# A change to a kernel

A Trainium2 kernel in Tile. Each change is traced through the code before it is run; then its result is given, and at the end why.

## The inputs

From the reference program:

~~~python
D_MODEL = 1024
BATCH = 1
SEQ = 512
DEPTH = 1
D_MIX = D_MODEL
HEAD_SIZE = 64
RWKV_DIM = D_MIX // 2
RWKV_HEADS = RWKV_DIM // HEAD_SIZE
POOL_DIM = D_MIX - RWKV_DIM
POOL_WINDOWS = (2, 4, 8, 16)
POOL_GROUPS = len(POOL_WINDOWS)
POOL_GROUP_DIM = POOL_DIM // POOL_GROUPS
DECAY_LORA = max(32, int(round(1.8 * D_MODEL ** 0.5 / 32)) * 32)
AAA_LORA = max(32, int(round(1.8 * D_MODEL ** 0.5 / 32)) * 32)
GATE_LORA = max(32, int(round(0.6 * D_MODEL ** 0.8 / 32)) * 32)
N_DIR = 2
RWKV_IN = 3 * RWKV_DIM + N_DIR * DECAY_LORA + N_DIR * AAA_LORA + GATE_LORA
D_IN = RWKV_IN + POOL_DIM
RWKV_SPLITS = (RWKV_DIM, 2 * RWKV_DIM, 3 * RWKV_DIM,
               3 * RWKV_DIM + N_DIR * DECAY_LORA,
               3 * RWKV_DIM + N_DIR * DECAY_LORA + N_DIR * AAA_LORA)
GN_EPS = 64e-5
RMS_EPS = 1e-5
N_KEYS = 128
N_EXPERTS = N_KEYS * N_KEYS
PEER_HEADS = 8
PEER_TOPK = 16
PEER_QDIM = 256
PEER_KHALF = PEER_QDIM // 2
PEER_BLOCK = 128
CHUNK = 64
N_PREV_CHUNKS = 8
def setup_inputs(seed=0):
    out = dict(first_inputs(seed))
    for name, value in second_inputs(seed + 1).items():
        if name != "x":
            out[name + "_2"] = value
    return out
def setup_inputs(seed=0):
    import zlib
    import numpy as np
    out = dict(_drawn_inputs(seed))
    spreads = {}
    factors = {'k_k': 3.299,
     'ln_x_w': 3.224,
     'ln_x_b': 3.119,
     'n1_g_2': 5.155,
     'n2_g_2': 5.327,
     'rel_bias_2': 4.732,
     'n3_g_2': 7.283,
     'nf_g_2': 2.781}
    for name, (base, spread) in spreads.items():
        noise = np.random.default_rng([zlib.crc32(name.encode()), seed]).standard_normal(out[name].shape)
        drawn = base * np.exp(spread * noise) if base else spread * noise
        out[name] = __import__('jax').numpy.asarray(drawn.astype(out[name].dtype))
    for name, factor in factors.items():
        out[name] = (out[name] * factor).astype(out[name].dtype)
    return out
~~~

## The kernel

This version passes the check below. Parts that the changes do not touch are left out, as marked.

~~~python
import math
from contextlib import ExitStack
import concourse.bass as bass
import concourse.tile as tile
from concourse import mybir
from concourse._compat import with_exitstack
F32 = mybir.dt.float32
F32R = mybir.dt.float32r
I32 = mybir.dt.int32
U32 = mybir.dt.uint32
AF = mybir.ActivationFunctionType
ALU = mybir.AluOpType
AX = mybir.AxisListType
PSUM = bass.MemoryType.PSUM
T = 512
D = 1024
KD = 8
NH = 8
CH = 64
LAM = math.exp(-0.5)
VEC = [
    ("norm1_w", 8), ("norm2_w", 8), ("norm_f_w", 8), ("n1_g_2", 8), ("n2_g_2", 8), ("n3_g_2", 8),
# ... lines 23 to 25 left out
VOFF = {}
# ... lines 27 to 30 left out
NVEC = _o
C_BO, C_CEN, C_MX, C_ML, C_RSF, C_I2, C_E32, C_M16, C_IND = 0, 128, 256, 384, 448, 960, 1024, 1056, 1088
NCST = 1090
def flip(ap):
    dims = [list(q) for q in ap.ap]
    step, n = dims[-1]
    dims[-1] = [-step, n]
    return bass.AP(tensor=ap.tensor, offset=ap.offset + step * (n - 1), ap=dims)
@with_exitstack
def tile_two_blocks(ctx: ExitStack, tc: tile.TileContext, a: dict, out: bass.AP):
    nc = tc.nc
    V, S, G, PE = nc.vector, nc.scalar, nc.gpsimd, nc.tensor
    def mk(c, name, bufs, space=None, side=None):
        kw = dict(space=space) if space is not None else {}
        return c.enter_context(tc.tile_pool(name=name, bufs=bufs, side=side, reuse_waits="tile", **kw))
    const = mk(ctx, "const", 1)
    ident = const.tile([128, 128], F32, name="ident")
    vec = const.tile([128, NVEC], F32, name="vec")
    nc.sync.dma_start(vec, a["vec"])
    ones = const.tile([128, 128], F32, name="ones")
    table = const.tile([128, 1], F32, name="table")
    V.memset(ones, 1.0)
    def vv(name, j):
        o = VOFF[name] + j
        return vec[:, o:o + 1]
    def split_r(hi, lo, src, eng):
        S.activation(hi, src, AF.Copy)
        eng.tensor_sub(lo, src, hi)
    nb = mk(ctx, "nb", 2)
    def scaled_split(hi, lo, x, g, eng=None):
        S.activation(hi, x, AF.Copy, scale=g)
        (eng or V).scalar_tensor_tensor(lo, x, g, hi, op0=ALU.mult, op1=ALU.subtract)
    def add_squares(acc, pool, tag, x, k, scale=1.0, bufs=None, eng=None):
        if k == 0:
            S.activation(acc, x, AF.Square, scale=scale)
            return
        sq = pool.tile([128, D if bufs else T], F32, tag=tag, name="sq", bufs=bufs)[:, :T]
        S.activation(sq, x, AF.Square, scale=scale)
        (eng or V).tensor_add(acc, acc, sq)
    def total(ps, *accs):
        for t in range(4):
            for n, acc in enumerate(accs):
                PE.matmul(ps[:, t:t + 1], acc[:, t * 128:(t + 1) * 128], ones[:, 0:1], start=n == 0,
                          stop=n == len(accs) - 1)
        return ps
    def inv_rms(ps, eps, mean=1.0 / D):
        ms = nb.tile([128, 4], F32, tag="ms", name="ms")
        V.tensor_scalar(ms, ps[:, :4], mean, eps, op0=ALU.mult, op1=ALU.add)
        S.activation(ms, ms, AF.Sqrt)
        rs = nb.tile([128, 4], F32, tag="rs", name="rs", bufs=3)
        V.reciprocal(rs, ms)
        return rs
    def spread(ps, rs, pool):
        for t in range(4):
            PE.matmul(ps[:, t * 128:(t + 1) * 128], rs[:, t:t + 1].to_broadcast([128, 128]), ident,
                      start=True, stop=True)
        rb = pool.tile([128, T], F32, tag="rb", name="rb")
        S.activation(rb, ps, AF.Copy)
        return rb
    class Lin:
        def __init__(self, pool, w, kd, loeng=None, bufs=3, rbufs=None, part=KD, k0=0):
            self.pool, self.w, self.kd, self.loeng, self.bufs = pool, w, kd, loeng or G, bufs
            self.rbufs, self.part, self.k0 = rbufs or bufs, part, k0
            self.parts = [(k, min(part, kd - k)) for k in range(0, kd, part)]
            self.ready = {}
        def load(self, *fs):
            for p, f in [(p, f) for p in range(len(self.parts)) for f in fs]:
                k0, n = self.parts[p]
                raw = self.pool.tile([128, self.part, 128], F32, tag="wraw", name="wraw", bufs=self.rbufs)
                nc.sync.dma_start(raw[:, :n], self.w[f, :, self.k0 + k0:self.k0 + k0 + n, :])
                hi = self.pool.tile([128, self.part, 128], F32R, tag="whi", name="whi", bufs=self.bufs)
                lo = self.pool.tile([128, self.part, 128], F32R, tag="wlo", name="wlo", bufs=self.bufs)
                split_r(hi[:, :n], lo[:, :n], raw[:, :n], self.loeng)
                self.ready[f, p] = (hi, lo)
        def mm(self, ps, f, xh, xl, m=128):
            if (f, 0) not in self.ready:
                self.load(f)
            n, last = 0, 3 * self.kd - 1
            for p, (k0, nk) in enumerate(self.parts):
                hi, lo = self.ready.pop((f, p))
                for w_, x_ in ((hi, xl), (lo, xh), (hi, xh)):
                    for k in range(nk):
                        PE.matmul(ps, w_[:, k, :m], x_[:, k0 + k, :], start=n == 0, stop=n == last)
                        n += 1
        def mm_rows(self, tiles, xh, xl):
            for _, f in tiles:
                if (f, 0) not in self.ready:
                    self.load(f)
            for p, (k0, nk) in enumerate(self.parts):
                got = [self.ready.pop((f, p)) for _, f in tiles]
                for k in range(nk):
                    for (ps, _), (hi, lo) in zip(tiles, got):
                        for n, (w_, x_) in enumerate(((hi, xl), (lo, xh), (hi, xh))):
                            PE.matmul(ps, w_[:, k, :], x_[:, k0 + k, :], start=k0 + k + n == 0,
                                      stop=k0 + k == self.kd - 1 and n == 2)
    dram = ctx.enter_context(tc.tile_pool(name="dram", bufs=1, space=bass.MemoryType.DRAM))
    xdram = a["xT"].rearrange("(k p) t -> p k t", p=128)
    x1_d = dram.tile([128, KD, T], F32, name="x1_d")
    cx1 = ctx.enter_context(ExitStack())
    with ExitStack() as c1:
        pooled_d = dram.tile([4, 128, T], F32, name="pooled_d")
        gate_d = dram.tile([4, 128, T], F32, name="gate_d")
        ppb = mk(c1, "ppb", 2, PSUM)
        ppf = mk(c1, "ppf", 2, PSUM)
        ppi = mk(c1, "ppi", 1, PSUM)
# ... lines 136 to 138 left out
        def psb(p=ppb):
            return p.tile([128, 512], F32, tag="ps", name="ps")
        cst = lw.tile([128, NCST], F32, name="cst")
        bones = cst[:, C_BO:C_BO + 128]
        ident2 = cst[:, C_I2:C_I2 + 64]
        lora = lw.tile([128, 2, T], F32, name="lora")
        mu = lw.tile([128, 16], F32, name="mu")
        V.tensor_add(mu, vec[:, VOFF["mu0"]:VOFF["mu0"] + 16], vec[:, VOFF["mu1"]:VOFF["mu1"] + 16])
        V.tensor_scalar(mu, mu, -1.0, 1.0, op0=ALU.mult, op1=ALU.add)
        oma = lw.tile([128, 4], F32, name="oma")
        V.tensor_scalar(oma, vec[:, VOFF["k_a"]:VOFF["k_a"] + 4], -1.0, 1.0, op0=ALU.mult, op1=ALU.add)
        nkk_ = lw.tile([128, 4], F32, name="nkk_")
# ... lines 151 to 155 left out
        hi = hp_.tile([128, KD, T], F32R, name="hi")
        lo = hp_.tile([128, KD, T], F32R, name="lo")
        pad = hp_.tile([128, T + 2], F32, name="pad")
# ... lines 159 to 162 left out
        with ExitStack() as c3:
            xp = mk(c3, "xp", 2)
            for k in range(KD):
                xk = xp.tile([128, T], F32, tag="xk", name="xk", bufs=4)
                nc.sync.dma_start(xk, xdram[:, k, :])
                if k == 0:
                    lin.load(*order[:2])
                    acc = xp.tile([128, T], F32, name="acc", bufs=1)
# ... lines 171 to 178 left out
        def shifted(ps, f, dst, m=128):
            V.tensor_mul(pad[:m, 1:T + 1], ps[:m, :], rb1[:m])
            S.activation(dst, pad[:m, 1:T + 1], AF.Copy, scale=mu[:m, f:f + 1])
            V.scalar_tensor_tensor(dst, pad[:m, 0:T], vv("mu0", f)[:m], dst, op0=ALU.mult, op1=ALU.add)
            V.scalar_tensor_tensor(dst, pad[:m, 2:T + 2], vv("mu1", f)[:m], dst, op0=ALU.mult, op1=ALU.add)
        sig = [tw.tile([m, T], F32, name=f"sig{m}") for m in (128, 32)]
        def gate():
            for i in range(4):
                gup = tw.tile([128, 2, 128], F32, tag="gup", name="gup", bufs=2)
                nc.sync.dma_start(gup[:, 0, :], a["g_up"][0:128, i * 128:(i + 1) * 128])
                nc.sync.dma_start(gup[:32, 1, :], a["g_up"][128:160, i * 128:(i + 1) * 128])
                pg = psb(ppw)
                PE.matmul(pg, gup[:, 0, :], sig[0], start=True, stop=False)
                PE.matmul(pg, gup[:32, 1, :], sig[1], start=False, stop=True)
                gt = tw.tile([128, T], F32, tag="sh", name="gt", bufs=2)
                S.activation(gt, pg, AF.Copy)
                nc.sync.dma_start(gate_d[i], gt)
        def pooling(g, ps):
            p = tw.tile([128, T + 32], F32, tag="pool0", name="pool0")
# ... lines 198 to 200 left out
            q = tw.tile([128, T + 32], F32, tag="pool1", name="pool1")
            q2 = tw.tile([128, T + 32], F32, tag="pool2", name="pool2")
# ... lines 203 to 207 left out
            ic = tw.tile([128, T], F32, tag="ic", name="ic")
# ... lines 209 to 212 left out
            pw = tw.tile([128, 128], F32, tag="pw", name="pw")
# ... lines 214 to 216 left out
            pl = tw.tile([128, T], F32, tag="sh", name="pl", bufs=2)
# ... lines 218 to 220 left out
        rkv_d = dram.tile([3, 3, 128, T], F32, name="rkv_d")
        def w_in(n):
# ... lines 223 to 230 left out
            if f < 12:
                n, i = "rkv"[f // 4], f % 4
                if i == 0:
                    t = rkv[n, i] = lw.tile([128, T], F32, tag=n, name=n, bufs=3 if n == "v" else 1)
                    shifted(ps, f, t)
                else:
                    t = tw.tile([128, T], F32, tag="sh", name="sh", bufs=2)
                    shifted(ps, f, t)
                    nc.sync.dma_start(rkv_d[f // 4, i - 1], t)
            elif f == 12:
                t = tw.tile([128, T], F32, tag="sh", name="sh", bufs=2)
# ... lines 242 to 245 left out
            elif f < 16:
                m = 128 if f == 14 else 32
                t = tw.tile([128, T], F32, tag="sh", name="sh", bufs=2)
# ... lines 249 to 255 left out
        tp = mk(c1, "tp2", 1)
        yt = {}
        Q = {}
        slots = [None] * 3
        def open_slots(n, side):
            c = c1.enter_context(ExitStack())
            slots[n] = (mk(c, f"slot{n}", 1, side=side), c)
        def c8(ap):
            return ap.rearrange("p (c t) -> p c t", t=64)
        def mm2(ps, w_, x_, start=True, stop=True):
            for j in (0, 64):
                PE.matmul(ps[j:j + 64], w_[j:j + 64], x_[j:j + 64], start=start, stop=stop, tile_position=(j, j))
        def c4(ps):
            return ps.rearrange("p (c t) -> p c t", t=128)
        mlow = cst[:, C_ML:C_ML + 64]
        mx = cst[:, C_MX:C_MX + 128]
        def head_scale(pp, sq, eps):
# ... lines 273 to 276 left out
            rs = tp.tile([128, 2, 8], F32, tag=f"rs{eps is None}", name="rs", bufs=2)
# ... lines 278 to 291 left out
        def front(i):
            pool = slots[i % 3][0]
            qd = Q[i] = {}
            if i:
                for q, n in enumerate("rkv"):
                    rkv[n, i] = lw.tile([128, T], F32, tag=n, name=n, bufs=3 if n == "v" else 1)
                    nc.sync.dma_start(rkv[n, i], rkv_d[q, i - 1])
            rT, kT, vT = rkv["r", i], rkv["k", i], rkv["v", i]
            wup = lw.tile([128, 4, 128], F32, tag="wup", name="wup", bufs=1)
            nc.sync.dma_start(wup, a["wa_up"][i])
            rbo = tp.tile([128, 128], F32, tag="rbo", name="rbo")
            G.tensor_scalar(rbo, bones, vv("r_k", i), None, op0=ALU.mult)
            sq = tp.tile([128, T], F32, tag="e2", name="sq")
            S.activation(sq, kT, AF.Square, scale=vv("k_k", i))
            nkk = tp.tile([128, T], F32, tag="nkk", name="nkk")
# ... lines 307 to 309 left out
            for d in range(2):
                for n, (tag, b) in enumerate((("sg", "w0"), ("at", "a0"))):
                    pz = psb(ppf)
                    PE.matmul(pz, wup[:, d * 2 + n, :], lora[:, n, :], start=True, stop=True)
                    t = tp.tile([128, T], F32, tag=tag, name=tag, bufs=2)
                    S.activation(t, flip(pz) if d else pz, AF.Sigmoid, bias=vv(b, d * 4 + i))
                    sga.append(t)
            gl = qd["gl"] = pool.tile([128, 2, 8, 128], F32, tag="gl", name="gl")
            rr = []
            for d in range(2):
                u = qd[d] = {}
                sg, at = sga[d * 2:d * 2 + 2]
                def fl(ap):
                    return flip(ap) if d else ap
                cs = tp.tile([128, T], F32, tag="e2", name="cs")
                V.tensor_tensor_scan(cs, cst[:, C_RSF:C_RSF + T], sg, 0.0, op0=ALU.mult, op1=ALU.add)
                en = tp.tile([128, T], F32, tag="e3", name="en")
                S.activation(en, cs, AF.Exp, scale=LAM)
                ex = tp.tile([128, 8, 65], F32, tag="e4", name="e4")
                G.memset(ex[:, :, 0:1], 1.0)
                S.activation(ex[:, :, 1:65], c8(cs), AF.Exp, scale=-LAM)
                za = tp.tile([128, 8, 64], F32, tag="za", name="za", bufs=2)
                V.tensor_mul(za, c8(fl(nkk)), ex[:, :, 0:64])
                rd = u["rd"] = pool.tile([128, 8, 128], F32, tag=f"rd{d}", name="rd")
# ... lines 334 to 336 left out
                kb = tp.tile([128, 8, 128], F32, tag="kb", name="kb")
                bt = tp.tile([128, T], F32, tag="bt", name="bt")
# ... lines 339 to 343 left out
                r_ = tp.tile([128, T], F32, tag="sg", name="r_", bufs=2)
                G.tensor_mul(r_, at, fl(rT))
                rr.append(r_)
                x_ = u["x"] = pool.tile([128, 8, 128], F32, tag=f"x{d}", name="x")
                kc = u["kc"] = pool.tile([128, 8, 128], F32, tag=f"kc{d}", name="kc")
                at_ = u["at"] = pool.tile([128, 8, 64], F32, tag=f"at{d}", name="at")
# ... lines 350 to 371 left out
            bon = qd["bon"] = tp.tile([128, T], F32, tag="bon", name="bon", bufs=3)
            V.tensor_mul(bon, pb, vT)
        def invert(i):
            qd = Q[i]
            lc = qd["gl"][:, :, :, 64:128]
            ld = inv.tile([128, 32, 32], F32, tag="ld", name="ld")
# ... lines 378 to 382 left out
            lr = inv.tile([128, 32, 32], F32, tag="lr", name="lr")
            V.transpose(lr.rearrange("p t s -> p s t"), ld.rearrange("p m s -> p s m"))
            lo16 = inv.tile([128, 16, 32], F32, tag="lo16", name="lo16")
            G.tensor_mul(lo16, ld[:, :16, :], mlo[:, None, :].to_broadcast([128, 16, 32]))
            tr = inv.tile([128, 32, 32], F32, tag="tr", name="tr")
            nc.sync.dma_start(tr.rearrange("p t s -> p (t s)"), a["eye32"])
            def blk(t_, r0, nr, c0, ncol, bc=None):
                dims = [list(q) for q in t_.ap]
                step = [32, 1]
                if bc == "r":
                    step[0] = 0
                if bc == "c":
                    step[1] = 0
                return bass.AP(tensor=t_.tensor, offset=t_.offset + r0 * 32 + c0,
                               ap=[dims[0], [16 * 33, 2], [step[0], nr], [step[1], ncol]])
            for n in range(15):
                nt, ns = 15 - n, n + 1
                tm = inv.tile([128, 128], F32, tag="tm", name="tm")
# ... lines 401 to 403 left out
            dt = inv.tile([128, 32, 32], F32, tag="ld", name="dt")
            V.transpose(dt.rearrange("p m t -> p t m"), tr)
            dn = inv.tile([128, 32, 32], F32, tag="lr", name="dn")
            V.transpose(dn.rearrange("p m s -> p s m"), tr.rearrange("p t s -> p s t"))
            th = qd["th"] = slots[i % 3][0].tile([128, 8, 2, 64], F32, tag="th", name="th")
            G.memset(th, 0.0)
            def m3(ps):
                return ps.rearrange("p (m s) -> p m s", s=32)
            def block(q, c0):
                return th[qsl[q], :, :, c0:c0 + 32].rearrange("p c d s -> p d c s")
# ... lines 414 to 418 left out
            p1 = inv.tile([128, 16, 32], F32, tag="lo16", name="p1")
# ... lines 420 to 427 left out
            tn = inv.tile([128, 2, 16, 32], F32, tag="tr", name="tn")
# ... lines 429 to 450 left out
        def solve(i):
# ... lines 452 to 455 left out
            vf = tp.tile([128, T], F32, tag="vf", name="vf")
# ... lines 457 to 487 left out
        def chain(i):
# ... lines 489 to 491 left out
            def out_(c, d, inter):
                n = 7 - c if d else c
                r_ = qd[d]["rd" if inter else "kc"][:, c, 0:64]
                mm2(po[:, n * 64:n * 64 + 64], th[:, c, d, :] if inter else qd["vt"][:, d, c, :],
                    flip(r_) if d else r_, start=not inter and c == 0 and d == 0, stop=inter and c == 7 and d == 1)
# ... lines 497 to 499 left out
            pzs = ppz.tile([128, 2, 2, 64], F32, tag="pz", name="pzs")
# ... lines 501 to 508 left out
        def back(i):
            qd = Q.pop(i)
            po = qd["po"]
            gt = tp.tile([128, T], F32, tag="gt", name="gt")
            nc.sync.dma_start(gt, gate_d[i])
            o = yt[i] = yb.tile([128, T], F32, tag="y", name="y") if i < 3 else tp.tile([128, T], F32, tag="nkk", name="y")
# ... lines 515 to 518 left out
            sq = tp.tile([128, T], F32, tag="vf", name="sq")
# ... lines 520 to 558 left out
        xt = xp.tile([128, KD, T], F32, name="xt")
# ... lines 560 to 562 left out
        def split2(k, src, xh, xl, eng):
            split_r(xh[:, k, :], xl[:, k, :], src, eng)
        def project(k0, n, xh, xl, done=False):
            lin = Lin(wp, a["w_out"], n, bufs=3, part=4, k0=k0)
            for f in range(KD):
                ps = psb(ppw)
                lin.mm(ps, f, xh, xl)
                V.tensor_add(xt[:, f, :], xt[:, f, :], ps)
                if done:
                    scaled_split(hu[:, f, :], lu[:, f, :], xt[:, f, :], vv("norm2_w", f))
                    add_squares(done, wp, "pd", xt[:, f, :], f)
        def operand():
            return [wp.tile([128, 4, T], F32R, tag=n, name=n) for n in ("ph", "pl")]
        ph, pl = operand()
        for k in range(4):
            t = wp.tile([128, T], F32, tag="pd", name="pd")
# ... lines 579 to 590 left out
        hu = xu.tile([128, KD, T], F32R, name="hu")
        lu = xu.tile([128, KD, T], F32R, name="lu")
        sums = wp.tile([128, T], F32, name="sums")
# ... lines 594 to 597 left out
    st_d = dram.tile([NS - LEAD, 128, ND], F32, name="st_d")
    gates_d = dram.tile([ND // TS, 128, 128, TS], F32, name="gates_d")
    hb = mk(ctx, "hb", 1)
    hi = hb.tile([128, KD, T], F32R, name="hi")
    lo = hb.tile([128, KD, T], F32R, name="lo")
    wb = mk(ctx, "wb", 3)
    def blin(w, kd, loeng=None):
        return Lin(wb, w, kd, loeng, bufs=3, rbufs=3)
    with ExitStack() as c1:
        pk = mk(c1, "pk", 1)
        pss = mk(c1, "pss", 2, PSUM)
        htok = pk.tile([128, D], F32, name="htok")
        acc = pk.tile([128, D], F32, name="acc")
        idx = pk.tile([128, 128], I32, name="idx")
        gw = pk.tile([128, 128], F32, name="gw")
        act = pk.tile([128, 128], F32, name="act")
        coef = pk.tile([128, 128], F32, name="coef")
        fence = pk.tile([128, 1], F32, name="fence")
# ... lines 616 to 621 left out
        def u_load(b):
            raw = wb.tile([128, KD, 128], F32, tag="wraw", name="uraw", bufs=3)
            nc.sync.dma_start(raw, a["peer_ut"][b])
            uh = wb.tile([128, KD, 128], F32R, tag="whi", name="uh")
            ul = wb.tile([128, KD, 128], F32R, tag="wlo", name="ul")
            split_r(uh, ul, raw, V)
            uld[b] = (uh, ul)
        def s_block(b):
# ... lines 630 to 635 left out
            ps = pss.tile([128, ND], F32, tag="pss", name="pss")
# ... lines 637 to 641 left out
            st = pk.tile([128, ND], F32, tag="st" if b < LEAD or b >= NS else "sp", name="st",
# ... lines 643 to 648 left out
        def s_again(b):
            st = held[b] = pk.tile([128, ND], F32, tag="st", name="st", bufs=LEAD + 2)
            nc.sync.dma_start(st, st_d[b - LEAD])
        def gather_dma(s, pool):
            if s >= 256:
                return
            tab, i = (a["peer_u"], s) if s < 128 else (a["peer_v"], s - 128)
            r = rows[s] = pool.tile([128, D], F32, tag="row", name="row", bufs=8 if s >= U1 else 5)
            G.indirect_dma_start(out=r, out_offset=None, in_=tab,
                                 in_offset=bass.IndirectOffsetOnAxis(ap=idx[:, i:i + 1], axis=0))
        def gather(s):
            r = rows.pop(s)
            if s < 128:
                V.scalar_tensor_tensor(r, r, 1.0, htok, op0=ALU.mult, op1=ALU.mult, accum_out=act[:, s:s + 1])
                if s == 127:
                    S.activation(coef, act, AF.Gelu)
                    V.tensor_mul(coef, coef, gw)
            else:
                V.scalar_tensor_tensor(acc, r, coef[:, s - 128:s - 127], acc, op0=ALU.mult, op1=ALU.add)
        with ExitStack() as c2:
# ... lines 669 to 672 left out
            io = hp_.tile([128, 128], F32, name="io")
            G.iota(io, pattern=[[1, 128]], base=0, channel_multiplier=0, allow_small_or_imprecise_dtypes=True)
            vals = hp_.tile([128, 4, 8, 2, 16], F32, name="vals")
            ids = hp_.tile([128, 4, 8, 2, 16], U32, name="ids")
            def top16(v_, i_, s_):
                n = s_.shape[-1]
                V.max(v_[:, 0:8], s_)
                V.max_index(i_[:, 0:8], v_[:, 0:8], s_)
                s2 = tp.tile([128, 128], F32, tag="mr", name="mr")
                V.match_replace(s2[:, :n], v_[:, 0:8], s_, -3.0e38)
                V.max(v_[:, 8:16], s2[:, :n])
                V.max_index(i_[:, 8:16], v_[:, 8:16], s2[:, :n])
            with ExitStack() as c3:
                tp = mk(c3, "tp4q", 2)
                np_ = mk(c3, "np4", 3)
                keys = np_.tile([128, 16, 128], F32, name="keys", bufs=1)
# ... lines 689 to 692 left out
                def normed(k):
                    h = np_.tile([128, T], F32, tag="h", name="h")
                    V.scalar_tensor_tensor(h, xt[:, k, :], vv("norm2_w", k), rb2, op0=ALU.mult, op1=ALU.mult)
                    split_r(hi[:, k, :], lo[:, k, :], h, G)
                    pt = ppt.tile([128, 512], F32, tag="pt", name="pt")
                    PE.transpose(pt[:, :128], h[:, ND:], ident)
                    S.activation(htok[:, k * 128:(k + 1) * 128], pt[:, :128], AF.Copy)
                first_ps = [pps.tile([128, 512], F32, tag="ps", name="ps") for n in range(2)]
                lin.mm_rows([(first_ps[f], f) for f in range(2)], hu, lu)
                for f in range(16):
                    if f < 2:
                        ps = first_ps[f]
                    else:
                        ps = pps.tile([128, 512], F32, tag="ps", name="ps")
# ... lines 707 to 709 left out
                    q = tp.tile([128, T], F32, tag="q", name="q")
                    V.tensor_mul(q, ps, rb2)
                    ps = ppt.tile([128, 512], F32, tag="pt", name="ps")
# ... lines 713 to 715 left out
                    s_ = tp.tile([128, 4, 128], F32, tag="s", name="s", bufs=2)
# ... lines 717 to 723 left out
            def route(t, out):
                v_, i_ = vals[:, t], ids[:, t]
                idf = tp.tile([128, 8, 2, 16], F32, tag="idf", name="idf", bufs=1)
                V.tensor_copy(idf, i_)
                cand = tp.tile([128, 8, 80], F32, tag="cand", name="cand", bufs=1)
                def b4(ap, n):
                    return ap[:, :, :, None].to_broadcast([128, 8, ap.shape[2], n])
# ... lines 731 to 735 left out
                top = tp.tile([128, 8, 16], F32, tag="top", name="top", bufs=1)
                pos = tp.tile([128, 8, 16], U32, tag="pos", name="pos", bufs=1)
# ... lines 738 to 740 left out
                ab = tp.tile([128, 2, 8, 16], U32, tag="ab", name="ab", bufs=1)
                V.tensor_scalar(ab[:, 0], pos, 3, None, op0=ALU.logical_shift_right)
                V.tensor_scalar(ab[:, 1], pos, 7, None, op0=ALU.bitwise_and)
                abf = tp.tile([128, 2, 8, 16], F32, tag="abf", name="abf", bufs=1)
                V.tensor_copy(abf, ab)
                ij = tp.tile([128, 2, 8, 16], F32, tag="ij", name="ij", bufs=1)
                late = tp.tile([128, 8, 16], F32, tag="late", name="late", bufs=1)
# ... lines 748 to 754 left out
                gt = tp.tile([128, 8, 16], F32, tag="gt", name="gt", bufs=1)
# ... lines 756 to 758 left out
                e12 = tp.tile([128, 2, 8, 16], F32, tag="e12", name="e12", bufs=1)
                for p in range(2):
                    for hh in range(2):
                        hs_ = slice(hh * 4, hh * 4 + 4)
                        oh = tp.tile([128, 4, 16, 16], F32, tag="oh", name="oh", bufs=2)
# ... lines 764 to 768 left out
                sm = tp.tile([128, 2, 8], F32, tag="sm", name="sm", bufs=1)
# ... lines 770 to 778 left out
                pt = ppt.tile([128, 512], F32, tag="pt", name="pt")
                for n, src in enumerate((e12[:, 0], e12[:, 1], gt)):
                    PE.transpose(pt[:, n * 128:(n + 1) * 128], src.rearrange("p h s -> p (h s)"), ident)
                tr = out[t] = tp.tile([128, 3, 128], F32, tag="gtr", name="gtr", bufs=2)
                S.activation(tr.rearrange("p a t -> p (a t)"), pt[:, :384], AF.Copy)
            done_ = [0, 0]
            def fill(n):
                for _ in range(n):
                    if done_[0] < NS - HOLD:
                        s_block(seq[done_[0]])
                        done_[0] += 1
            def row_u():
                n = done_[1]
                if n < U1:
                    if n + 4 < U1:
                        gather_dma(n + 4, rp)
                    gather(n)
                    done_[1] += 1
            def gates(t, tr, other):
                for hf in range(128 // TS):
                    stg = tp.tile([128, 128, TS], F32, tag="stg", name="stg", bufs=2)
                    for q in range(TS // 8):
                        t0 = hf * TS + q * 8
                        oo = [tp.tile([128, 8, 128], F32, tag=f"o{n}", name=f"o{n}") for n in range(2)]
# ... lines 803 to 807 left out
                        for e in (0, 4):
                            pg = ppg.tile([128, 4, 128], F32, tag="pg", name="pg")
# ... lines 810 to 840 left out
        xt = xbig.tile([128, KD, T], F32, name="xt")
        with ExitStack() as c2:
# ... lines 843 to 845 left out
            pv = [psv.tile([128, 512], F32, name=f"pv{n}") for n in range(6)]
            vld, gld, sp = {}, {}, {}
            def v_dma(b, gates=True):
                raw = vp_.tile([128, D], F32, tag="vraw", name="vraw", bufs=3)
                nc.sync.dma_start(raw, a["peer_v"][b * 128:(b + 1) * 128, :])
                vld[b] = raw
                if b % 4 == 0 and gates:
                    v_gate(b)
            def v_gate(b):
                gt = vp_.tile([128, ND // TS, 4, TS], F32, tag="gate", name="gate")
                nc.sync.dma_start(gt, gates_d[:, :, b:b + 4, :].rearrange("g p b t -> p g b t"))
                for i in range(4):
                    gld[b + i] = gt[:, :, i, :]
            def v_hi(b):
                vh = vp_.tile([128, D], F32R, tag="vh", name="vh")
                S.activation(vh, vld[b], AF.Copy)
                vld[b] = (vld[b], vh)
            def v_lo(b):
                raw, vh = vld[b]
                vl = vp_.tile([128, D], F32R, tag="vl", name="vl")
                V.tensor_sub(vl, raw, vh)
                vld[b] = (vh, vl)
            def g_mul(b):
                st = held[b]
                V.tensor_mul(st.rearrange("p (g t) -> p g t", t=TS), st.rearrange("p (g t) -> p g t", t=TS), gld.pop(b))
            def g_split(b):
                st = held.pop(b)
                gh = gp.tile([128, ND], F32R, tag="gh", name="gh")
                gl = gp.tile([128, ND], F32R, tag="gl", name="gl")
                split_r(gh, gl, st, V)
                sp[b] = (gh, gl)
# ... lines 877 to 879 left out
            def gs(b):
                return U1 + (256 - U1) * sum(cost[:b]) // sum(cost)
# ... lines 882 to 899 left out
            for b in range(128):
# ... lines 901 to 920 left out
                for t in range(NT_):
                    ts_ = slice(t * 128, (t + 1) * 128)
                    for q, (l_, r_) in enumerate(((gl, vh), (gh, vl), (gh, vh))):
                        for e in range(2):
                            PE.matmul(pv[t * 2 + e], l_[:, ts_], r_[:, e * 512:(e + 1) * 512],
                                      start=b == 0 and q == 0, stop=b == 127 and q == 2)
            by_hand.close()
            tok = [gp.tile([128, D], F32, tag="row", name="tok", bufs=8) for _ in range(NT_)]
# ... lines 929 to 931 left out
            gc = gp.tile([128, KD], F32, name="gc", bufs=1)
            of, og = VOFF["norm_f_w"], VOFF["n1_g_2"]
            V.tensor_mul(gc, vec[:, of:of + KD], vec[:, og:og + KD])
            acc1 = gp.tile([128, D], F32, tag="row", name="acc1", bufs=8)[:, :T]
            acc2 = gp.tile([128, D], F32, tag="row", name="acc2", bufs=8)[:, :T]
            for k in range(KD):
                pt = pss.tile([128, 512], F32, tag="pss", name="pt")
# ... lines 939 to 945 left out
            r1 = inv_rms(total(pss.tile([128, 512], F32, tag="pss", name="pn"), acc1), 1e-5)
            r2 = gp.tile([128, 4], F32, name="r2", bufs=1)
            V.tensor_mul(r2, r1, r1)
            V.tensor_mul(r2, r2, total(pss.tile([128, 512], F32, tag="pss", name="pn"), acc2)[:, :4])
            r2 = inv_rms(r2, 1e-6)
            V.tensor_mul(r2, r2, r1)
            rbf = spread(pss.tile([128, 512], F32, tag="pss", name="pn"), r1, nx)
            rb = spread(pss.tile([128, 512], F32, tag="pss", name="pn"), r2, nx)
    def normed_f():
        for k in range(KD):
            V.scalar_tensor_tensor(xt[:, k, :], xt[:, k, :], vv("norm_f_w", k), rbf, op0=ALU.mult, op1=ALU.mult)
    def follow(ppn, sqp, gname):
        acc = sqp.tile([128, T], F32, tag="acc", name="acc", bufs=1)
        def feed(k):
# ... lines 960 to 962 left out
            if k == KD - 1:
                last = sqp.tile([128, T], F32, tag="sq", name="last")
# ... lines 965 to 969 left out
            if not gname:
                S.activation(xt[:, k, :], xt[:, k, :], AF.Copy, scale=vv("nf_g_2", k))
            if last is not None:
                ps = total(ppn.tile([128, 512], F32, tag="ps", name="ps"), acc, last)
                feed.rs = inv_rms(ps, 1e-6)
                feed.ps = ppn.tile([128, 512], F32, tag="ps", name="ps")
                feed.rb = spread(feed.ps, feed.rs, nx)
        return feed
    def ffn(wi, wo, rb, gname, first=None, last=False):
        with ExitStack() as c2:
            hp_ = mk(c2, "hpf", 1)
            tp = mk(c2, "tpf", 2)
            ppn = mk(c2, "ppnf", 2, PSUM)
            pps = mk(c2, "ppsf", 6, PSUM)
            dh = hp_.tile([128, 22, T], F32R, name="dh")
            dl = hp_.tile([128, 22, T], F32R, name="dl")
            lin = blin(wi, KD)
            lout = blin(wo, 22)
            order = [n * 22 + f for f in range(22) for n in range(2)]
            for n in range(3):
                lin.load(order[n])
            first_ps = [pps.tile([128, 512], F32, tag="ps", name="ps") for n in range(3)]
            lin.mm_rows(list(zip(first_ps, order)), hi, lo)
            def product(n):
                if n < 3:
                    ps = first_ps[n]
                else:
                    ps = pps.tile([128, 512], F32, tag="ps", name="ps")
                    lin.mm(ps, order[n], hi, lo)
                if n + 3 < 44:
                    lin.load(order[n + 3])
                return ps
            for f in range(22):
                pg = product(2 * f)
                pu = product(2 * f + 1)
                sg = tp.tile([128, T], F32, tag="sg", name="sg")
                V.tensor_mul(sg, pg, rb)
                S.activation(sg, sg, AF.Silu)
                up = tp.tile([128, T], F32, tag="up", name="up")
# ... lines 1009 to 1014 left out
            for f in range(KD):
                ps = pps.tile([128, 512], F32, tag="ps", name="ps")
                lout.mm(ps, f, dh, dl)
                V.scalar_tensor_tensor(xt[:, f, :], ps, 0.5, xt[:, f, :], op0=ALU.mult, op1=ALU.add)
                feed(f)
            if last:
# ... lines 1021 to 1029 left out
    with ExitStack() as c1:
        hp_ = mk(c1, "hpm", 1)
        ppl = mk(c1, "ppl", 2, PSUM, side="right")
        lin = blin(a["w_in_2"], KD)
        la, lb = blin(a["w_a"], 4), blin(a["w_b"], 4)
        oh_ = hp_.tile([128, 8, T], F32R, name="oh_")
        ol_ = hp_.tile([128, 8, T], F32R, name="ol_")
        qka = hp_.tile([128, 4, 2, T], F32, name="qka")
        qki = hp_.tile([128, 5, T], F32, name="qki")
        va = hp_.tile([128, 4, T], F32, name="va")
        ga = [qka[:, f // 2, f % 2, :] for f in range(KD)]
        gb = [qki[:, f, :] for f in range(5)] + [va[:, f, :] for f in range(3)]
        def mm(lin_, f, xh, xl, pool=ppl, m=128):
            ps = pool.tile([128, 512], F32, tag="ps", name="ps")
            lin_.mm(ps[:m], f, xh, xl, m)
            return ps
        with ExitStack() as c2:
            qp = mk(c2, "qp", 1)
            qb = qp.tile([128, 4, T], F32, name="qb")
            kb = qp.tile([128, T], F32, name="kb")
            vb = qp.tile([128, 4, 128], F32, name="vb")
            wi = qp.tile([128, 4, 8], F32, name="wi")
            tp = mk(c2, "tpa", 2)
            pps = mk(c2, "ppsa", 2, PSUM)
            ppt = mk(c2, "ppta", 2, PSUM)
            ppo = mk(c2, "ppoa", 1, PSUM)
            ppi = mk(c2, "ppia", 1, PSUM)
            lin.load(0)
            rope = qp.tile([128, 2, T], F32, name="rope")
            nc.sync.dma_start(rope, a["rope"])
            rperm = qp.tile([128, 128], F32, name="rperm")
            nc.sync.dma_start(rperm, a["rperm"])
            sel = qp.tile([128, 3, T], F32, name="sel")
            quad = qp.tile([128, 128], F32, name="quad")
            V.memset(quad, 0.0)
            V.memset(quad[0:64, 64:128], -1.0e30)
            def rows(f, dst, m=128):
                ps = mm(lin, f, hi, lo, m=m)
                if f + 1 < 39:
                    lin.load(f + 1)
                V.tensor_mul(dst, ps[:m], n2.rb[:m])
            def rotate(src, dst, m=128):
                pr = ppt.tile([128, 512], F32, tag="pt", name="pr")
                PE.matmul(pr[:m], rperm[:m, :m], src, start=True, stop=True)
                t1 = tp.tile([128, T], F32, tag="r", name="t1", bufs=3)
                G.tensor_mul(t1[:m], src, rope[:m, 0, :])
                t2 = tp.tile([128, T], F32, tag="r", name="t2", bufs=3)
                V.tensor_mul(t2[:m], pr[:m], rope[:m, 1, :])
                V.tensor_add(dst, t1[:m], t2[:m])
            def roped(f, dst):
                rows(f, dst)
                rotate(dst, dst)
            def tokens(f, dst):
                fm = tp.tile([128, T], F32, tag="r", name="fm", bufs=3)
                rows(f, fm)
                pt = ppt.tile([128, 512], F32, tag="pt", name="pt")
                for t in range(4):
                    PE.transpose(pt[:, t * 128:(t + 1) * 128], fm[:, t * 128:(t + 1) * 128], ident)
                S.activation(dst, pt.rearrange("p (t m) -> p t m", m=128), AF.Copy)
            def select(qt):
                n = (qt + 1) * 128
                ts_ = slice(qt * 128, (qt + 1) * 128)
                sc = tp.tile([128, T], F32, tag="isc", name="isc", bufs=1)
                for h in range(8):
                    js = slice((h % 2) * 64, (h % 2) * 64 + 64)
                    ps = ppi.tile([128, 512], F32, tag="ps", name="ps")
                    PE.matmul(ps[:, :n], qki[js, h // 2, ts_], qki[js, 4, :n], start=True, stop=True)
                    r = tp.tile([128, T], F32, tag="r", name="r", bufs=3)
                    S.activation(r[:, :n], ps[:, :n], AF.Relu, scale=0.125)
                    if h == 0:
                        V.tensor_scalar(sc[:, :n], r[:, :n], wi[:, qt, 0:1], None, op0=ALU.mult)
                    else:
                        V.scalar_tensor_tensor(sc[:, :n], r[:, :n], wi[:, qt, h:h + 1], sc[:, :n],
                                               op0=ALU.mult, op1=ALU.add)
                V.memset(sc[0:64, n - 64:n], -1.0e30)
                for _ in range(16):
                    m8 = tp.tile([128, 8], F32, tag="m8", name="m8")
                    V.max(m8, sc[:, :n])
                    V.match_replace(sc[:, :n], m8, sc[:, :n], -3.0e38)
                V.tensor_scalar(sel[:, qt - 1, :n], sc[:, :n], -2.0e38, -1.0e30, op0=ALU.is_gt, op1=ALU.mult)
            def attend(br, i, qt, bias=None):
                n = (qt + 1) * 128
                ts_ = slice(qt * 128, (qt + 1) * 128)
                js = [slice(j * 64, j * 64 + 64) for j in range(2)]
                po = ppo.tile([128, 128], F32, tag="po", name="po")
                ps = [pps.tile([128, 512], F32, tag="ps", name="ps") for j in range(2)]
                for c in range(0, n, 256):
                    cs = slice(c, min(c + 256, n))
                    for j in range(2):
                        q_, k_ = (qka[js[j], i, 0, ts_], qka[js[j], i, 1, cs]) if br == 0 else \
                            (qb[js[j], i, ts_], kb[js[j], cs])
                        PE.matmul(ps[j][:, cs], q_, k_, start=True, stop=True)
                sm = tp.tile([128, 4, 2], F32, tag="sm", name="sm", bufs=4)
                p = [tp.tile([128, T], F32, tag="p", name="p", bufs=3) for j in range(2)]
                for j in range(2):
                    bs = bias[:, j, T - n:T] if br == 0 else sel[:, qt - 1, :n] if qt else quad
                    V.scalar_tensor_tensor(p[j][:, :n], ps[j][:, :n], 0.125, bs, op0=ALU.mult, op1=ALU.add)
                    V.tensor_reduce(sm[:, 0, j:j + 1], p[j][:, :n], axis=AX.X, op=ALU.max)
                V.tensor_scalar(sm[:, 1], sm[:, 0], -1.0, None, op0=ALU.mult)
                for j in range(2):
                    S.activation(p[j][:, :n], p[j][:, :n], AF.Exp, bias=sm[:, 1, j:j + 1], accum_out=sm[:, 2, j:j + 1])
                V.reciprocal(sm[:, 3], sm[:, 2])
                pn = []
                for j in range(2):
                    V.tensor_scalar(p[j][:, :n], p[j][:, :n], sm[:, 3, j:j + 1], None, op0=ALU.mult)
                    pt = ppt.tile([128, 512], F32, tag="pt", name="pt")
                    for kt in range(qt + 1):
                        ks = slice(kt * 128, (kt + 1) * 128)
                        PE.transpose(pt[:, ks], p[j][:, ks], ident)
                    t = tp.tile([128, T], F32, tag="pn", name="pn", bufs=3)
                    S.activation(t[:, :n], pt[:, :n], AF.Copy)
                    pn.append(t)
                for kt in range(qt + 1):
                    for j in range(2):
                        v_, v0 = (va, (2 * i + j) * 64) if br == 0 else (vb, j * 64)
                        PE.matmul(po[js[j], :], v_[:, kt, v0:v0 + 64], pn[j][:, kt * 128:(kt + 1) * 128],
                                  start=kt == 0, stop=kt == qt)
                split_r(oh_[:, br * 4 + i, ts_], ol_[:, br * 4 + i, ts_], po, V)
            for f in range(4):
                roped(f, qki[:, f, :])
            fm = tp.tile([128, T], F32, tag="r", name="fm", bufs=3)
            rows(4, fm)
            rotate(fm[:64], qki[:64, 4, :], 64)
            nc.sync.dma_start(qki[64:, 4, :], qki[:64, 4, :])
            pt = ppt.tile([128, 512], F32, tag="pt", name="pt")
            for t in range(4):
                PE.transpose(pt[:, t * 128:(t + 1) * 128], fm[:, t * 128:(t + 1) * 128], ident)
            S.activation(wi, pt.rearrange("p (t m) -> p t m", m=128)[:, :, 64:72], AF.Copy, scale=8 ** -0.5)
            for i in range(4):
                bias = tp.tile([128, 2, T], F32, tag="bias", name="bias")
# ... lines 1160 to 1162 left out
                tokens(7 + 3 * i, va[:, :, i * 128:(i + 1) * 128])
                for qt in range(4):
                    attend(0, i, qt, bias)
                if i < 3:
                    select(i + 1)
            roped(17, kb)
            tokens(18, vb)
            def others():
                for f in range(8):
                    rows(23 + f, ga[f])
                    yield
                S.activation(qka[:, 0:2], qka[:, 0:2], AF.Sigmoid)
                S.activation(qka[:, 2:4], qka[:, 2:4], AF.Sigmoid)
                for f in range(8):
                    rows(31 + f, gb[f])
                    yield
                    V.tensor_mul(ga[f], ga[f], mm(la, f, oh_[:, 0:4, :], ol_[:, 0:4, :]))
            beside = others()
            for i in range(4):
                roped(19 + i, qb[:, i, :])
                for qt in range(4):
                    attend(1, i, qt)
                    next(beside, None)
            for _ in beside:
                pass
        with ExitStack() as c2:
            mp = mk(c2, "mp", 1)
            tp = mk(c2, "tpg", 2)
            ppn = mk(c2, "ppnm", 2, PSUM)
            pps = mk(c2, "ppsg", 4, PSUM)
            mh = mp.tile([128, KD, T], F32R, name="mh")
            ml = mp.tile([128, KD, T], F32R, name="ml")
            S.activation(qki, qki, AF.Sigmoid)
            S.activation(va[:, 0:3], va[:, 0:3], AF.Sigmoid)
            lo2 = blin(a["w_out_2"], KD, V)
            for f in range(KD):
                pb = mm(lb, f, oh_[:, 4:8, :], ol_[:, 4:8, :], pps)
                sg = tp.tile([128, T], F32, tag="sg", name="sg")
                V.tensor_mul(sg, gb[f], pb)
# ... lines 1202 to 1204 left out
            first_ps = [pps.tile([128, 512], F32, tag="ps", name="ps") for f in range(2)]
            lo2.mm_rows(list(zip(first_ps, range(2))), mh, ml)
            for f in range(KD):
                ps = first_ps[f] if f < 2 else mm(lo2, f, mh, ml, pps)
                V.tensor_add(xt[:, f, :], xt[:, f, :], ps)
                n3(f)
    ffn(a["ffn2_w_in"], a["ffn2_w_out"], n3.rb, None, last=True)
def _layout(inputs):
    import numpy as np
# ... lines 1214 to 1216 left out
    def cols(v):
        v = np.asarray(v).reshape(-1)
        n = -(-v.size // 128)
        p = np.zeros(n * 128, v.dtype)
        p[:v.size] = v
        return p.reshape(n, 128).T
    def lin(w):
        d, n = w.shape
        return c(w.reshape(d // 128, 128, n // 128, 128).transpose(2, 1, 0, 3))
# ... lines 1226 to 1260 left out
    o["wq"] = lin(f["peer_wq"][0])
    o["keys"] = c(f["peer_keys"][0].reshape(16, 128, 128).transpose(2, 0, 1))
    o["peer_u"] = c(f["peer_u"][0])
    o["peer_ut"] = c(f["peer_u"][0].reshape(128, 128, 8, 128).transpose(0, 3, 2, 1))
# ... lines 1265 to 1268 left out
    w = f["w_in_2"][0]
    qa, ka, va, qb, kb, vb, qi, ki, wi, ga, gb = np.split(w, np.cumsum(
        [512, 512, 512, 512, 128, 128, 512, 64, 8, 1024])[:10], axis=1)
    pair = [4 * j + i for i in range(4) for j in range(2)]
    qbp = qb.reshape(D, 8, 64)[:, pair].reshape(D, 512)
    cut = [slice(i * 128, i * 128 + 128) for i in range(4)]
    o["w_in_2"] = lin(np.concatenate(
        [qi, ki, wi, np.zeros((D, 56), w.dtype)] + [m[:, c_] for c_ in cut for m in (qa, ka, va)]
        + [kb, vb, qbp, ga, gb], axis=1))
    o["w_a"] = lin(f["w_branch_a_2"][0])
# ... lines 1279 to 1299 left out
def kernel(**inputs):
# ... lines 1301 to 1307 left out
    aps = {n: nc.dram_tensor(n, v.shape, _mybir.dt.from_np(v.dtype), kind="ExternalInput").ap()
           for n, v in arrays.items()}
    out = nc.dram_tensor("out", (D, T), F32, kind="ExternalOutput").ap()
# ... lines 1311 to 1315 left out
~~~

## The check

Each version is built for the chip and then run in the instruction-level simulator with its race detector on. The run must end, and the outputs must be finite and agree with the reference within bounds. A version can fail by a data race, a semaphore race, a deadlock, NaN or inf, wrong values, a read of memory that it has not written, or a refusal by the build. The simulator fills memory that was never written with NaN and refuses most reads of bytes that still belong to an earlier tile. Tile gives a tile its slot at its first write; tiles of one tag take their slots in the order in which the code first writes them, while other ready work may be reordered; a deadlock over slots is found when the kernel is built.

## Change 1, to the kernel above

~~~diff
--- before.py
+++ after.py
@@ -1052,8 +1052,7 @@
             tp = mk(c2, "tpa", 2)
             pps = mk(c2, "ppsa", 2, PSUM)
             ppt = mk(c2, "ppta", 2, PSUM)
-            ppo = mk(c2, "ppoa", 1, PSUM)
-            ppi = mk(c2, "ppia", 1, PSUM)
+            ppo = mk(c2, "ppoa", 2, PSUM)
             lin.load(0)
             rope = qp.tile([128, 2, T], F32, name="rope")
             nc.sync.dma_start(rope, a["rope"])
@@ -1090,22 +1089,28 @@
                 n = (qt + 1) * 128
                 ts_ = slice(qt * 128, (qt + 1) * 128)
                 sc = tp.tile([128, T], F32, tag="isc", name="isc", bufs=1)
-                for h in range(8):
-                    js = slice((h % 2) * 64, (h % 2) * 64 + 64)
-                    ps = ppi.tile([128, 512], F32, tag="ps", name="ps")
-                    PE.matmul(ps[:, :n], qki[js, h // 2, ts_], qki[js, 4, :n], start=True, stop=True)
-                    r = tp.tile([128, T], F32, tag="r", name="r", bufs=3)
-                    S.activation(r[:, :n], ps[:, :n], AF.Relu, scale=0.125)
-                    if h == 0:
-                        V.tensor_scalar(sc[:, :n], r[:, :n], wi[:, qt, 0:1], None, op0=ALU.mult)
-                    else:
-                        V.scalar_tensor_tensor(sc[:, :n], r[:, :n], wi[:, qt, h:h + 1], sc[:, :n],
-                                               op0=ALU.mult, op1=ALU.add)
+                for i in range(4):
+                    ps = [pps.tile([128, 512], F32, tag="ps", name="ps") for j in range(2)]
+                    for j in range(2):
+                        js = slice(j * 64, j * 64 + 64)
+                        PE.matmul(ps[j][:, :n], qki[js, i, ts_], qki[js, 4, :n], start=True, stop=True)
+                    for j in range(2):
+                        h = 2 * i + j
+                        r = tp.tile([128, T], F32, tag="r", name="r", bufs=3)
+                        S.activation(r[:, :n], ps[j][:, :n], AF.Relu, scale=0.125)
+                        if h == 0:
+                            V.tensor_scalar(sc[:, :n], r[:, :n], wi[:, qt, 0:1], None, op0=ALU.mult)
+                        else:
+                            V.scalar_tensor_tensor(sc[:, :n], r[:, :n], wi[:, qt, h:h + 1], sc[:, :n],
+                                                   op0=ALU.mult, op1=ALU.add)
+                    yield
                 V.memset(sc[0:64, n - 64:n], -1.0e30)
-                for _ in range(16):
+                for k in range(16):
                     m8 = tp.tile([128, 8], F32, tag="m8", name="m8")
                     V.max(m8, sc[:, :n])
                     V.match_replace(sc[:, :n], m8, sc[:, :n], -3.0e38)
+                    if k % 2:
+                        yield
                 V.tensor_scalar(sel[:, qt - 1, :n], sc[:, :n], -2.0e38, -1.0e30, op0=ALU.is_gt, op1=ALU.mult)
             def attend(br, i, qt, bias=None):
                 n = (qt + 1) * 128
@@ -1155,6 +1160,7 @@
             for t in range(4):
                 PE.transpose(pt[:, t * 128:(t + 1) * 128], fm[:, t * 128:(t + 1) * 128], ident)
             S.activation(wi, pt.rearrange("p (t m) -> p t m", m=128)[:, :, 64:72], AF.Copy, scale=8 ** -0.5)
+            keys = (None for qt in (1, 2) for _ in select(qt))
             for i in range(4):
                 bias = tp.tile([128, 2, T], F32, tag="bias", name="bias")
                 nc.sync.dma_start(bias, a["bias"][:, 2 * i:2 * i + 2, :])
@@ -1163,8 +1169,9 @@
                 tokens(7 + 3 * i, va[:, :, i * 128:(i + 1) * 128])
                 for qt in range(4):
                     attend(0, i, qt, bias)
-                if i < 3:
-                    select(i + 1)
+                    if i:
+                        for _ in range(2):
+                            next(keys, None)
             roped(17, kb)
             tokens(18, vb)
             def others():
@@ -1180,9 +1187,15 @@
             beside = others()
             for i in range(4):
                 roped(19 + i, qb[:, i, :])
-                for qt in range(4):
+            keys = select(3)
+            for qt in range(4):
+                if qt == 3:
+                    for _ in keys:
+                        pass
+                for i in range(4):
                     attend(1, i, qt)
                     next(beside, None)
+                    next(keys, None)
             for _ in beside:
                 pass
         with ExitStack() as c2:
~~~

### Trace

1. The diff, hunk by hunk.
 - Pools: `ppo` goes from one buffer to two, and `ppi` (one buffer) is removed.
 - `select`: score PSUM tiles now come from `pps`, tag "ps", two per pair of heads. Tags "r", "isc" and "m8" stay. A `yield` follows each head pair and each odd `k` of the 16 rounds, so `select` is now a generator.
 - New `keys = (None for qt in (1, 2) for _ in select(qt))` before the branch-a loop.
 - The branch-a loop drops `select(i + 1)` and, for `i` of 1 to 3, calls `next(keys, None)` twice after each `attend(0, i, qt, bias)`.
 - Branch b: all four `roped(19 + i, ...)` run first, `keys = select(3)` follows, and `qt` becomes the outer loop with a drain at `qt == 3`. Indices touched: `qb[:, i]`, `sel[:, qt - 1]`, `qki`, `ga`, `gb`.

2. PSUM banks. Before: `ppl` 2, `pps` 2, `ppt` 2, `ppo` 1, `ppi` 1, eight in all. After: `ppl` 2, `pps` 2, `ppt` 2, `ppo` 2, eight again. The Trainium skill's PSUM page gives 8 banks of 2 KiB, and each [128, 512] fp32 tile fills one. No printed user of `ppi` in this scope survives the edit. The space fits.

3. Can the shared `pps` tag lock up? One pass of `select` makes two tiles, writes both by matmul, and reads both with `S.activation(r[:, :n], ps[j][:, :n], AF.Relu, ...)` before the `yield`. `attend` makes two tiles and reads both into `p[j]` before returning. No `pps` tile is live across a yield, so the next pair waits only on reads already traced. For "r" with three slots, each `r` is consumed by the next V line. Nothing circular appears.

4. Are the new matmuls legal? Heads 2i and 2i+1 take partitions 0:64 and 64:128 of `qki`, so they sit on different row tiles. The PSUM page warns that different row tiles must not write one bank together. `ps[0]` and `ps[1]` are separate full-bank tiles, so they do not. `start=True, stop=True` on each one overwrites its output. Head mapping: the old `qki[js, h // 2]` with h = 2i+j equals the new `qki[js, i]`, and `wi[:, qt, h]` matches. The accumulation order h = 0..7 is kept.

5. `sc` lives across yields under tag "isc", bufs=1. Within one `select` it is the only live one. The second `select` writes its `sc` only after the first has traced its last read. No other printed line uses "isc". "m8" with two slots has no reader beyond its own round. This closes.

6. How many yields does one `select` have? Four head pairs give 4. Rounds k = 1, 3, 5, 7, 9, 11, 13, 15 give 8. Total 12, the last one after k = 15. The line `V.tensor_scalar(sel[:, qt - 1, :n], sc[:, :n], -2.0e38, ...)` stands after that last yield, so it runs only on a thirteenth resume.

7. Are there enough resumes in branch a? `keys` chains qt = 1 and qt = 2, which is 24 yields. Calls to `next`:
 - i = 0: none.
 - i = 1: 4 × 2 = 8. These cover the four pair passes of select(1) and rounds to k = 7.
 - i = 2: calls 9 to 16. Call 12 stops at k = 15 of select(1). Call 13 resumes it, writes `sel[:, 0, :256]`, starts select(2) and stops after its first pair. Calls 14 to 16 do pairs 1, 2 and 3.
 - i = 3: calls 17 to 24. Each does two rounds, and call 24 stops at the yield after k = 15 of select(2).
 
 There is no call 25. The write `sel[:, 1, :384]` of select(2) is therefore not traced at this point.

8. Is it traced later? The next use of the name is `keys = select(3)`, which replaces the old generator. Discarding a suspended generator does not run the code after its yield. No loop drains the old one: `for _ in keys: pass` at `qt == 3` drains select(3). Nothing else printed writes `sel[:, 1]`: `sel` is made by `qp.tile([128, 3, T], ...)`, has no memset, and its only writer is the last line of `select`.

9. Who reads it? In branch b, `attend(1, i, 2)` has `bs = ... sel[:, qt - 1, :n] if qt else quad` with qt = 2, n = 384, so it reads `sel[:, 1, :384]` as the bias operand of `V.scalar_tensor_tensor(p[j]...)`. That runs for i = 0 with j = 0 first. The tile has its slot through the write of `sel[:, 0]`, but bytes 2048 to 3583 of its row have no write. They hold either the simulator's NaN fill or an earlier tile's bytes, and a read of the latter is refused. This holds on every schedule, because the instruction does not exist.

10. select(3). `next(keys, None)` runs after each of the 12 attends of qt = 0, 1, 2, leaving it at its twelfth yield. At qt = 3 the drain runs the `sel[:, 2, :512]` write before `attend(1, 0, 3)`. Row 2 is covered, and row 0 was covered by call 13.

11. Could `others()` overwrite `qki` under select(3)? `gb[0]` is `qki[:, 0]`. `next(beside)` calls 1 to 8 write `ga` (`qka`), which branch b does not read. Call 9, at qt = 2, i = 0, writes `gb[0]`. The `qki` reads of select(3) are in its first four resumes, at qt = 0. The order is kept, and Tile tracks this write after read.

12. Weight loads. `rows(19)` to `rows(22)` now run in sequence, each loading f + 1. `rows(22)` loads 23, which `rows(23, ga[0])` pops. Each load has one pop, with at most about two `lin` entries waiting in three slots. `la` loads one more inside its own `mm`, which fits. `qb[:, i]` for all i is written before the first `attend(1, ...)`.

13. Weighing. Banks, slots, head mapping, `qki` reuse and weight order all close. One fault stands and is certain: 24 resumes meet 24 yields, so the final mask write for qt = 2 is dropped, and `attend(1, 0, 2)` reads row 1 of `sel` unwritten. NaN in the output would only follow from that same read, so the read is met first. The forecast is a failure by a read of memory that was never written or still belongs to an earlier tile.

Verdict before the run: it reads memory that it has not written, or goes out of bounds (chance of passing: 3 in 100).

### Result

The version read memory that it had not written, or went out of bounds.

~~~text
RuntimeError: Attempt to read data for sbuf tensor sel_20104 (id: 2845) accessed memory that's potentially conflicting with
  - dl_17763 (line 985, id: 2571)
~~~

## Trying a fix

Steps 7 to 9 found this fault. The message's `sel_20104` is the `sel` tile whose row 1, read by `attend(1, 0, 2)`, was never written; id 2845 is its own. `dl_17763`, line 985, id 2571, is the earlier tile still owning those bytes. The old generator needs draining before its name is rebound.

~~~diff
--- before.py
+++ after.py
@@ -1188,4 +1188,6 @@
             for i in range(4):
                 roped(19 + i, qb[:, i, :])
+            for _ in keys:
+                pass
             keys = select(3)
             for qt in range(4):
~~~

The drain gives the chained generator its twenty-fifth resume, so `sel[:, 1, :384]` is written before `attend(1, 0, 2)` reads it, and before `select(3)` takes the one "isc" slot. No tile, bank or weight load is added. The remaining risk is a fault hidden by the first, in the reordered branch b or in `others()`. The counts for these close in steps 10 to 12, so a pass is likely. Chance of passing: 94 in 100.

The patched version passed the check.

The run confirms that one more resume before the name is rebound lets the version pass; the patched version was not run on a chip. It is a cure: the missing mask write is now emitted before its read. Only the tail of `select(2)` is added, with no wait, tile or PSUM bank beyond its own, and nothing of the change is given up. The later drain at `qt == 3` already covers `select(3)`, so no other place needs mending.

## Why change 1 failed

The deciding rule is Python's: code after a `yield` runs only on a further resume, and rebinding the only name of a suspended generator discards what is left of it. The refusal of another tile's bytes is the checker's stated rule. Before the change `select` was a plain function, run to its end at each call. On a chip the mask write would be missing too, and stale bytes would be added to the scores: harm, by the code, not run.

The trace in hindsight. The forecast of a failure was right. Steps 6 to 9 decided it, and their counts hold when recounted. Step 9 left open whether the bytes held NaN fill or an earlier tile's data; the message settles it for the bytes it caught. The closings on banks, `pps` slots, `sc`, `qki` order and weight loads agree with the patched version, which keeps those lines and passed; the failing run does not test the `qki` order past its stop. The runs showed no second fault.

To carry over. When a function becomes a generator resumed a fixed number of times, count yields against resumes and check that any statement after the last `yield` gets one resume more, before its name is reassigned and its result read.
